# A change to a kernel

A Trainium2 kernel in Tile. Each change is traced through the code before it is run; then its result is given, and at the end why.

## The inputs

From the reference program:

~~~python
D_MODEL = 1024
BATCH = 1
SEQ = 1024
DEPTH = 1
NSA_HEADS = 8
NSA_KV_GROUPS = 2
NSA_HEAD_DIM = 64
CMP_BLOCK = 32
CMP_STRIDE = 16
CMP_HIDDEN = 128
SEL_BLOCK = 64
SEL_TOPK = 8
WINDOW = 512
Q_BLOCK = 128
GLA_HEADS = 4
GLA_DK = 64
GLA_DV = 128
GLA_CHUNK = 64
GLA_LOWRANK = 16
GLA_TAU = 16.0
D_FF = 2816
EPS = 1e-6
NEG_INF = -1e30
FORCE = 1e9
NSA_Q_W = NSA_HEADS * NSA_HEAD_DIM
NSA_KV_W = NSA_KV_GROUPS * NSA_HEAD_DIM
GLA_K_W = GLA_HEADS * GLA_DK
GLA_V_W = GLA_HEADS * GLA_DV
D_MIX = NSA_Q_W + GLA_V_W
IN_SPLITS = (NSA_Q_W, NSA_KV_W, NSA_KV_W, NSA_KV_W, NSA_KV_W, NSA_KV_W, NSA_KV_W, NSA_HEADS * 3, GLA_K_W, GLA_K_W, GLA_V_W, GLA_V_W, GLA_LOWRANK)
D_IN_PROJ = sum(IN_SPLITS)
kernel_name = 'nsa_gla_macaron_hybrid'
_drawn_inputs = setup_inputs
def setup_inputs(seed: int = 0) -> dict:
    key = jax.random.key(seed)
    ks = jax.random.split(key, 24)
    f32 = jnp.float32
    def nrm(k, shape, scale):
        return jax.random.normal(k, shape, f32) * scale
    def gain(k, n):
        return 1.0 + 0.02 * jax.random.normal(k, (DEPTH, n), f32)
    L = DEPTH
    return {
        'x': nrm(ks[0], (BATCH, SEQ, D_MODEL), 1.0),
        'ffn1_norm': gain(ks[1], D_MODEL),
        'ffn1_w_gate': nrm(ks[2], (L, D_MODEL, D_FF), D_MODEL ** -0.5),
        'ffn1_w_up': nrm(ks[3], (L, D_MODEL, D_FF), D_MODEL ** -0.5),
        'ffn1_w_down': nrm(ks[4], (L, D_FF, D_MODEL), D_FF ** -0.5),
        'mix_norm': gain(ks[5], D_MODEL),
        'w_in': nrm(ks[6], (L, D_MODEL, D_IN_PROJ), D_MODEL ** -0.5),
        'nsa_pe_k': nrm(ks[7], (L, CMP_BLOCK, NSA_HEAD_DIM), 0.02),
        'nsa_w1_k': nrm(ks[8], (L, CMP_BLOCK * NSA_HEAD_DIM, CMP_HIDDEN), (CMP_BLOCK * NSA_HEAD_DIM) ** -0.5),
        'nsa_w2_k': nrm(ks[9], (L, CMP_HIDDEN, NSA_HEAD_DIM), CMP_HIDDEN ** -0.5),
        'nsa_pe_v': nrm(ks[10], (L, CMP_BLOCK, NSA_HEAD_DIM), 0.02),
        'nsa_w1_v': nrm(ks[11], (L, CMP_BLOCK * NSA_HEAD_DIM, CMP_HIDDEN), (CMP_BLOCK * NSA_HEAD_DIM) ** -0.5),
        'nsa_w2_v': nrm(ks[12], (L, CMP_HIDDEN, NSA_HEAD_DIM), CMP_HIDDEN ** -0.5),
        'gla_w_a2': nrm(ks[13], (L, GLA_LOWRANK, GLA_K_W), GLA_LOWRANK ** -0.5),
        'gla_b_a': nrm(ks[14], (L, GLA_K_W), 0.1),
        'gla_norm': gain(ks[15], GLA_DV),
        'w_out': nrm(ks[16], (L, D_MIX, D_MODEL), D_MIX ** -0.5),
        'ffn2_norm': gain(ks[17], D_MODEL),
        'ffn2_w_gate': nrm(ks[18], (L, D_MODEL, D_FF), D_MODEL ** -0.5),
        'ffn2_w_up': nrm(ks[19], (L, D_MODEL, D_FF), D_MODEL ** -0.5),
        'ffn2_w_down': nrm(ks[20], (L, D_FF, D_MODEL), D_FF ** -0.5),
        'final_norm': 1.0 + 0.02 * jax.random.normal(ks[21], (D_MODEL,), f32),
    }
def setup_inputs(seed=0):
    import zlib
    import numpy as np
    out = dict(_drawn_inputs(seed))
    spreads = {}
    factors = {'ffn1_norm': 5.148,
     'mix_norm': 3.223,
     'nsa_pe_k': 200.0,
     'nsa_pe_v': 200.0,
     'gla_b_a': 3.404,
     'gla_norm': 21.069,
     'ffn2_norm': 29.276,
     'final_norm': 20.714}
    for name, (base, spread) in spreads.items():
        noise = np.random.default_rng([zlib.crc32(name.encode()), seed]).standard_normal(out[name].shape)
        drawn = base * np.exp(spread * noise) if base else spread * noise
        out[name] = __import__('jax').numpy.asarray(drawn.astype(out[name].dtype))
    for name, factor in factors.items():
        out[name] = (out[name] * factor).astype(out[name].dtype)
    return out
~~~

## The kernel

This version passes the check below. Parts that the changes do not touch are left out, as marked.

~~~python
from contextlib import ExitStack
import concourse.bass as bass
import concourse.tile as tile
from concourse import mybir
F32 = mybir.dt.float32
R32 = mybir.dt.float32r
BF = mybir.dt.bfloat16
I32 = mybir.dt.int32
AF = mybir.ActivationFunctionType
OP = mybir.AluOpType
AX = mybir.AxisListType
PSUM = bass.MemoryType.PSUM
D = 1024
# ... lines 14 to 31 left out
class Layer:
    def __init__(self, ctx, tc, ins, out, dbg):
        self.ctx, self.tc, self.nc = ctx, tc, tc.nc
        self.ins, self.out, self.dbg = ins, out, dbg
# ... lines 36 to 54 left out
        self.side, self.owed, self.turn = [], 0, False
# ... lines 56 to 81 left out
        if any(w is self.wtile[i] for w, _ in self.wrest):
            self.settle()
        return self.wtile[i]
    def warm(self, bank, n):
        for _ in range(n):
            self.nc.tensor.matmul(bank, self.blank, self.blank[:, None].to_broadcast([128, 4, 128]), start=True, stop=True,
                                  skip_group_check=True)
# ... lines 89 to 158 left out
    def pair(self):
        return self.pp[1].tile([128, 2, 512], F32, name="pair", tag="s", bufs=2)
    def one_bank(self, i):
        return (self.ps if i < 4 else self.pp[1]).tile([128, 512], F32, name="bank", tag=f"b{i}")
# ... lines 163 to 168 left out
    def mm3(self, ps, w, x, first, last):
        mm = self.nc.tensor.matmul
        mm(ps, w[0], x[0], start=first, stop=False, skip_group_check=True)
        mm(ps, w[0], x[1], start=False, stop=False, skip_group_check=True)
        mm(ps, w[1], x[0], start=False, stop=last, skip_group_check=True)
    def weights(self, srcs):
        self.wsrc, self.wraw, self.wtile, self.wrest, self.wnext = list(srcs), {}, {}, [], 0
# ... lines 176 to 181 left out
    def fetch(self, n=1):
        for _ in range(n):
# ... lines 184 to 186 left out
            if self.ring[self.away.get(i, i % 6)] is None and self.room(self.ringkind) < 2:
# ... lines 188 to 197 left out
    def settle(self):
        for w, raw in self.wrest:
            for j in range(2):
                self.nc.vector.tensor_tensor(w[j][:, 1], raw[:, j * 512:j * 512 + 512], w[j][:, 0].bitcast(F32), OP.subtract)
                if w is self.wtile.get(self.double):
# ... lines 203 to 205 left out
    def squares(self, st, x, ts, k, eng, first="acc"):
# ... lines 207 to 210 left out
        elif n == 1 and first == "acc":
# ... lines 212 to 225 left out
    def rms(self, st, bank=3, gap=1):
        nc = self.nc
        sums = st["sums"]
        nt = sums[0].shape[1] // 128
        ss = (self.one_bank(bank) if isinstance(bank, int) else bank[0])[:, :nt]
        for i, sq in enumerate(sums):
            for tt in range(nt):
                nc.tensor.matmul(ss[:, tt:tt + 1], sq[:, tt * 128:tt * 128 + 128], self.ones, start=(i == 0 and tt == 0),
                                 stop=(i == len(sums) - 1 and tt == nt - 1), skip_group_check=True)
# ... lines 235 to 237 left out
        nc.vector.tensor_scalar(v, ss, 1.0 / D, EPS, op0=OP.mult, op1=OP.add)
# ... lines 239 to 243 left out
        for tt in range(nt):
            nc.tensor.matmul(st["rb"][:, tt * 128:tt * 128 + 128], r[:, tt:tt + 1].to_broadcast([128, 128]),
                             self.ident, start=(tt == 0), stop=(tt == nt - 1), skip_group_check=True)
        yield
    def norm(self, st, x, h, which, half, bank=3, inplace=False, wait=0, pace=1, gap=1):
# ... lines 249 to 255 left out
    def normed(self, rb, x, h, which, half, inplace=False, pace=1):
        nc = self.nc
        ts = slice(half * 512, half * 512 + 512)
# ... lines 259 to 278 left out
    def combine(self, x, B, n0, pace=1):
        nc = self.nc
        lo, hi = slice(0, 512), slice(512, T)
# ... lines 282 to 296 left out
        for name, k0, ts in (("T2", 4, hi), ("T3", 0, hi), ("T1", 0, lo), ("T4", 4, lo)):
# ... lines 298 to 312 left out
            lows[-1] = lambda low=lows[-1], name=name, t=t: (low(), B.update({name: t}))
# ... lines 314 to 316 left out
    def ffn(self, w, B, rb, std, late, load, raws, hooks, D=0):
        nc = self.nc
        S, V, G, W, X, Y, Z, Q, L = [], {}, [], {}, {}, {}, {}, {}, {}
# ... lines 320 to 323 left out
        pd = self.dram.tile([FT, 128, 512], F32, name="pd") if D else None
        E, H = {}, []
        head = list(range(2, D)) + list(range(min(D, 2)))
        minus = lambda o, p, q: nc.vector.tensor_tensor(o, p, q, OP.subtract)
        def stock():
            if not S:
                S.extend(self.take("TA", "S", F32) for _ in range(2))
            return S
# ... lines 332 to 338 left out
        def ahead(n, parts=(0, 1)):
# ... lines 340 to 342 left out
            for i in parts:
                if 2 * j + i < D:
# ... lines 345 to 349 left out
        def early(f, q):
            return q == "A12" and f < D
        def source(f, q):
            if early(f, q):
                return E[f // 2][:, f % 2 * 512:f % 2 * 512 + 512]
            if q[0] == "S":
# ... lines 356 to 358 left out
        def ready(f, q, kinds):
            if q == "A11" and f >= std:
                V[f] = [self.take("RTA", "v", F32) for _ in range(2)]
            if q == "A12" and f >= max(std, D):
# ... lines 363 to 366 left out
            def low():
                nc.vector.tensor_tensor(t[:, 1], a, t[:, 0].bitcast(F32), OP.subtract)
                if early(f, q):
                    if f % 2:
                        n = head.index(f) // 2
                        E.pop(f // 2)
                        if n + 3 < D // 2:
                            ahead(n + 3)
                        elif n == D // 2 - 3:
# ... lines 376 to 379 left out
                if q == "S2" and f < D:
# ... lines 381 to 392 left out
        def product(f, q, b, bank, first, last, post=None, keep=False):
            def mm():
# ... lines 395 to 399 left out
                for k in range(4):
                    ks = slice(k * 128, k * 128 + 128)
# ... lines 402 to 409 left out
        def both(i, banks, post):
            def mm():
                for m, k in ((0, 0), (0, 1), (1, 0), (1, 1), (0, 2), (1, 2), (0, 3), (1, 3)):
                    ks = slice(k * 128, k * 128 + 128)
                    wt, bt = W[0, f"A{m + 1}{i + 1}"], B[f"u{i + 1}1"]
# ... lines 415 to 419 left out
            for m in range(2):
                q = f"A{m + 1}{i + 1}"
                seq.append(((0, q), lambda kinds, q=q: ready(0, q, kinds), mm if m else lambda: None, post if m else None))
        def first2():
            def mm():
                ps = [one(f) for f in (2, 3)]
                for k in range(4):
                    ks = slice(k * 128, k * 128 + 128)
# ... lines 428 to 438 left out
        def one(f):
            Z[f] = self.one_bank((f + sets[0]) % 6)
            return Z[f]
        def save(f):
            def post():
# ... lines 444 to 447 left out
                if f == D - 3 and len(H) > 1:
                    self.free(H.pop())
            return post
        def recall(f):
            if 1 < f < D:
                send(kept()[:, f % 2], pd[f])
        def weigh(f):
            if f < D and rb() is not None:
# ... lines 456 to 486 left out
        def plain(f, half):
            def gate():
# ... lines 489 to 492 left out
                if scale is not None:
# ... lines 494 to 496 left out
                if scale is not None:
# ... lines 498 to 517 left out
            for m in range(2):
                for i in range(2):
                    product(f, f"A{m + 1}{i + 1}", f"{kind}{i + 1}{half + 1}", lambda m=m: bank(m), i == 0, i == 1,
# ... lines 521 to 523 left out
        def strassen(f):
            def pair():
                if f not in X:
                    X[f], Y[f] = [self.one_bank((f - FT) % 2 * 2 + i) for i in range(2)]
                    partner(f)
                    recall(f + 1)
                return X[f]
# ... lines 531 to 534 left out
            def p1():
                st["a"] = self.nt.tile([128, 512], F32, name="hf")
                snap(st["a"], X[f])
                if f < D:
# ... lines 539 to 541 left out
            def p2():
                a = st["a"]
                t = st["t"] = extra()[1][:, f % 2]
                nc.vector.tensor_tensor(a, kept()[:, f % 2] if f < D else Z.pop(f), a, OP.add)
# ... lines 546 to 569 left out
            return {1: lambda: product(f, "A11", "11", pair, True, True, p1),
                    2: lambda: product(f, "A12", "21", z, True, True, p2),
                    6: lambda: product(f, "S2", "T2", pair, False, True, p6),
                    7: lambda: product(f, "S3", "T3", y, True, True),
                    5: lambda: product(f, "S1", "T1", pair, False, True, p5),
                    3: lambda: product(f, "S4", "22", pair, False, True, p3),
# ... lines 576 to 578 left out
        row = lambda f, i: w[f, 2, :, i * 512:i * 512 + 512]
# ... lines 580 to 584 left out
        for j, p in enumerate(zip(twos(("w", 6), lambda k: row(HK + k, 1)), opnd(6), opnd(7))):
            r = [(("R", k), [w[k, 2]]) for k in range(2 * j, min(2 * j + 2, HK))]
            loads += [r[0], *p, *r[1:]]
        for j, p in enumerate(zip(twos(("w", 3), lambda k: row(HK + k, 0)), opnd(5), opnd(4))):
# ... lines 589 to 593 left out
        def stream(room, n=99):
            while loads and n and self.room("TA") > room and (len(have) < AHEAD2 or not room):
                key, srcs = loads.pop(0)
                t = have[key] = self.take("TA", "in", F32)
                for i, src in enumerate(srcs):
# ... lines 599 to 653 left out
        def second(q, k):
            one = q in (1, 6, 5, 3)
            half, og = {1: (0, 0), 2: (0, 0), 6: (0, 1), 7: (1, 1), 5: (1, 1), 4: (0, 1), 3: (1, 0)}[q]
            ts = slice(half * 512, half * 512 + 512)
            def mm(js, ks, cs=slice(0, 512)):
                if one not in banks:
                    banks[one] = [self.one_bank(i) for i in ((0, 1, 6, 7) if one else (2, 3, 4, 5))]
                for j in js:
                    for k in ks:
                        a, b, o = a2[q, k], b2[q, k], slice(j * 128, j * 128 + 128)
                        self.mm3(banks[one][j][:, cs], (a[:, 0, o], a[:, 1, o]), (b[:, 0, cs], b[:, 1, cs]),
# ... lines 665 to 669 left out
            def store(j, cs=slice(0, 512)):
                ot, tc = og * 4 + j, slice(ts.start + cs.start, ts.start + cs.stop)
                nc.vector.scalar_tensor_tensor(x_[0][:, ot, tc], banks[one][j][:, cs], 0.25, x_[0][:, ot, tc],
# ... lines 673 to 686 left out
            if k == HK - 1:
                for cs in hooks.get("parts", (slice(0, 512),)):
                    for j in range(4):
                        seq.append((("3", j), None, lambda j=j, cs=cs: mm((j,), last, cs),
                                    lambda j=j, cs=cs: store(j, cs)))
# ... lines 692 to 696 left out
        if D:
# ... lines 698 to 700 left out
            for f in head[2 * begun:-1]:
                product(f, "A12", "21", lambda f=f: one(f), True, True, save(f))
        for f in range(std, FT):
            groups[f][1]()
            if D and f == std:
                product(head[-1], "A12", "21", lambda: one(head[-1]), True, True, save(head[-1]))
            if f > std:
                groups[f - 1][3]()
            if f >= D:
# ... lines 710 to 718 left out
        turn = len(seq)
# ... lines 720 to 738 left out
        def step(i=None):
            n = at_[0]
            key, make = seq[n][:2]
            if make and key not in made:
                kinds = "TAR" if n < turn else "TA"
                if key == self.hold and n > i:
                    return False
                if key[0] == "2":
                    if (i is None or n > i) and self.room("TA") < (6 if key[1] == 5 else 5):
                        return False
                    stream(7 if n >= turn else 4)
                elif i is not None and n > i and self.room(kinds) < 2 + self.reserve:
# ... lines 751 to 760 left out
        def go():
            for i, (key, _, mm, post) in enumerate(seq):
# ... lines 763 to 766 left out
                if i == turn:
# ... lines 768 to 773 left out
                if key[1] in gone and key[0] == (head[-1] if D and key[1] == "A12" else FT - 1):
# ... lines 775 to 782 left out
                if i == turn - 1:
                    self.free(*G, *H)
            self.free(*S, *s2.values())
        if D:
# ... lines 787 to 792 left out
    def fm(self, i, h, half, often=2, end=KT, last=KT):
        (p, start), self.begun = self.begun or (self.bank(), 0), None
        w = self.weight(i)
        for k in range(start, end):
            ks = slice(k % 4 * 128, k % 4 * 128 + 128)
# ... lines 798 to 802 left out
    def fm2(self, i, h, half):
        p, w = self.bank(), self.weight(i)
        for k in range(KT):
            wk = w[k // 4][:, 0, k % 4 * 128:k % 4 * 128 + 128]
            for n in range(2):
                self.nc.tensor.matmul(p, wk, h[half][k][:, n], start=(k + n == 0), stop=(k == KT - 1 and n == 1),
                                      skip_group_check=True)
# ... lines 810 to 815 left out
    def tm(self, p, ws, n, h, i, ks=range(KT), first=True, last=True):
        half, ts = i // 4, slice(i % 4 * 128, i % 4 * 128 + 128)
        per = 1024 // n
        mm = self.nc.tensor.matmul
        for k in ks:
            c = k % per * n
            w = self.weight(ws + k // per)[c // 512]
            c = slice(c % 512, c % 512 + n)
            a, b = h[half][k][:, 0, ts], h[half][k][:, 1, ts]
            f, l = first and k == 0, last and k == KT - 1
            mm(p, a, w[:, 0, c], start=f, stop=False, skip_group_check=True)
            mm(p, a, w[:, 1, c], start=False, stop=False, skip_group_check=True)
            mm(p, b, w[:, 0, c], start=False, stop=l, skip_group_check=True)
            if k % 2:
                self.tick()
    def gates_and_decays(self, gsT, gT, gates, la, wa, w3):
        nc = self.nc
        nc.scalar.activation(w3, wa, AF.Copy)
        nc.vector.tensor_tensor(w3[64:], wa[64:], w3[64:].bitcast(F32), OP.subtract)
        pg = self.pair()[:, 0, :256].rearrange("p (i c) -> p i c", i=8)
        for i in range(8):
            nc.tensor.transpose(pg[:, i], gT[:, i * 128:i * 128 + 128], self.ident[:32, :32])
        nc.scalar.activation(gates, pg, AF.Tanh, scale=0.5)
        nc.vector.tensor_scalar(gates, gates, 0.5, 0.5, op0=OP.mult, op1=OP.add)
        yield
        zs = []
        for j in range(4):
            if j % 2 == 0:
                pair = self.pair()
            z = pair[:, j % 2].rearrange("p (i c) -> p i c", i=2)
            for i in range(2):
                c = (2 * j + i) * 128
                nc.tensor.matmul(z[:, i], gsT[:96, c:c + 128], w3, start=(i == 0), stop=(i == 1),
                                 skip_group_check=True)
            nc.scalar.activation(la[:, 2 * j:2 * j + 2], z, AF.Abs)
            zs.append(z)
            yield
        nc.scalar.activation(la, la, AF.Exp, scale=-1.0)
        yield
        nc.scalar.activation(la, la, AF.Ln, bias=1.0)
        yield
        yield
        for j, z in enumerate(zs):
            lj = la[:, 2 * j:2 * j + 2]
            nc.vector.scalar_tensor_tensor(lj, z, 0.0, lj, op0=OP.min, op1=OP.subtract)
        yield
    def gla(self, h, qk, la, gv, wr, og_dram, one, work):
        nc, tc, ins = self.nc, self.tc, self.ins
        cg = one.tile([128, 256], F32, name="cg")
# ... lines 865 to 885 stand in the diff
            eb = work.tile([128, 2, 128], F32, name="eb", bufs=3)
            split = lambda t: t.rearrange("p a (c t) -> p a c t", c=2)
            nc.scalar.activation(split(eb), b, AF.Exp)
            ki = work.tile([128, 2, 128], F32, name="ki")
            nc.scalar.activation(split(ki), b, AF.Exp, scale=-1.0)
            bl = work.tile([128, 2, 2, 1], F32, name="bl")
            nc.vector.tensor_copy(bl, b[:, :, :, 63:64])
            es = work.tile([128, 2, 2, 64], F32, name="es")
            nc.vector.tensor_tensor(es, bl.to_broadcast([128, 2, 2, 64]), b, OP.subtract)
            nc.scalar.activation(es, es, AF.Exp)
            nc.vector.tensor_tensor(ki, qk[:, 2:4, ts], ki, OP.mult)
            kst = es.rearrange("p a c t -> p a (c t)")
            nc.vector.tensor_tensor(kst, qk[:, 2:4, ts], kst, OP.mult)
            D[i].update(eb=eb, ki=ki, kst=kst)
# ... lines 900 to 939 stand in the diff
                nc.scalar.activation(og.rearrange("p (r j) t -> p j r t", j=2)[:, j], o[j], AF.Square)
            ss = work.tile([128, 4], F32, name="ss")
            nc.vector.tensor_reduce(ss, og, AX.X, OP.add)
            nc.vector.tensor_scalar(ss, ss, 4.0 / 128, 4.0 * EPS, op0=OP.mult, op1=OP.add)
            nc.gpsimd.tensor_tensor(ss, ss, self.mhalf[:, :4], OP.pow)
            og = self.nt.tile([128, 512], F32, name="sq").rearrange("p (h t) -> p h t", h=4)
            for hd in range(4):
                nc.vector.scalar_tensor_tensor(og[:, hd], o[hd % 2][:, hd // 2], ss[:, hd:hd + 1], sg[:, hd],
                                               op0=OP.mult, op1=OP.mult)
            return og
        def out(i, og, parts):
            n = 4 // len(parts)
            ot = work.tile([128, 2, 512], R32, name="ot", bufs=1)
            for hd in range(4):
                nc.tensor.transpose(parts[hd // n][:, hd % n], og[:, hd], self.ident)
            for k, pT in enumerate(parts):
                o = ot[:, :, k * n * 128:(k + 1) * n * 128].rearrange("p s (r t) -> p s r t", r=n)
                self.split(o[:, 0], o[:, 1], pT)
            half, ts = i // 4, slice(i % 4 * 128, i % 4 * 128 + 128)
            for s in range(2):
                nc.sync.dma_start(og_dram[half][:, s, 4:8, ts],
# ... lines 961 to 975 stand in the diff
        yield
        for i in range(8):
            pr = self.one_bank(i % 2 * 2)
# ... lines 979 to 1010 stand in the diff
            if og is not None:
                out(i - 1, og, [t[:, 2:] for t in o4])
            og = finish(i, o, sg)
        self.later(4)
        yield
        out(7, og, [self.one_bank(3).rearrange("p (h t) -> p h t", h=4)])
    def compress(self, X, Kc, Vc, one):
        nc, tc, ins = self.nc, self.tc, self.ins
        for t in (Vc, Kc):
            nc.vector.memset(t.bitcast(F32), 0.0)
        W = []
        for b in range(2):
            W.append([one.tile([128, 16, 128], F32, name="w1"), one.tile([128, 64], F32, name="w2"),
                      one.tile([128, 16], F32, name="pe")])
            for t, n in zip(W[b], ("w1", "w2", "pe")):
                nc.scalar.dma_start(t, ins[n][b])
        yield
        def product(b):
            w1, _, pe = W[b]
            m = one.tile([128, 16, 128], F32, name="m", bufs=1)
            nc.gpsimd.tensor_tensor(m, w1, pe[:, :, None].to_broadcast([128, 16, 128]), OP.mult)
            return m
        m = product(0)
        yield
        for b, (w1, w2, pe) in enumerate(W):
            p = self.one_bank(3)
            pz = p[:, :126].rearrange("p (g n) -> p g n", g=2)
            pb = one.tile([128, 128], F32, name="pb", bufs=1)
            nc.vector.tensor_reduce(pb, m.rearrange("p j h -> p h j"), AX.X, OP.add)
            if b == 0:
                m = product(1)
            for j in range(16):
                nc.tensor.matmul(pz, w1[:, j], X[b][:, :, j % 8, j // 8:j // 8 + 63], start=(j == 0), stop=False,
                                 skip_group_check=True)
                if j % 8 == 7:
                    yield
            nc.tensor.matmul(p[:, 128:129], pb, self.ones, start=False, stop=True, skip_group_check=True)
            z = one.tile([128, 126], F32, name="z")
            nc.vector.tensor_copy(z, p[:, :126])
            nc.vector.tensor_scalar(z, z, p[:, 128:129], None, op0=OP.add)
            u = one.tile([128, 126], F32, name="u")
# ... lines 1052 to 1057 left out
            c = one.tile([64, 128], F32, name="c", bufs=1)
# ... lines 1059 to 1065 left out
            else:
# ... lines 1067 to 1070 left out
                for g in range(2):
                    cg = c[:63, g * 64:g * 64 + 64]
                    hi = one.tile([64, 64], R32, name="hi")
                    nc.scalar.activation(hi[:63], cg, AF.Copy)
                    for s in (slice(0, 63), slice(64, 127)):
                        nc.vector.tensor_copy(Vc[s, g, :64], hi[:63].bitcast(F32))
                        nc.vector.tensor_tensor(Vc[s, g, 64:], cg, hi[:63].bitcast(F32), OP.subtract)
    def queries(self, w, q0, h, Qfd, Q1d, K2, masks, st, early, start):
        nc, tc, ins = self.nc, self.tc, self.ins
        cm, idb, cs = masks
        nc.gpsimd.dma_start(cm, ins["c_mask"])
        nc.gpsimd.dma_start(idb, ins["c_ident"])
        nc.sync.dma_start(cs, ins["c_sel"])
        for b in range(2):
            for g in range(2):
                nc.gpsimd.dma_start(K2[b, g][64:], ins["c_kx"][b])
        for r, half in [(0, 0), (0, 1)] + [(r, half) for half in HF for r in (1, 2, 3)]:
# ... lines 1088 to 1092 left out
            bs = slice(half * 4, half * 4 + 4)
# ... lines 1094 to 1102 left out
    def keys(self, w, h, K1, K2, V, between):
        nc = self.nc
        for b in range(2):
            for half in range(2):
                ts = slice(half * 512, half * 512 + 512)
# ... lines 1108 to 1132 left out
    def compressed(self, b, Q, masks, scr, small, bank, out, pcd, seld):
        nc = self.nc
        cm, idb, cs = masks
        many = lambda t: t[:, :, None].to_broadcast([128, 8, 64])
# ... lines 1137 to 1140 left out
        nc.tensor.matmul(s, self.ident_r, Q[:, 1].bitcast(R32), start=True, stop=False,
                         skip_group_check=True)
        for r in range(4):
            nc.tensor.matmul(s[:, 2 * r:2 * r + 2], Q[:, 0, r * 128:r * 128 + 128], self.Kc, start=False, stop=(r == 3),
                             skip_group_check=True)
# ... lines 1146 to 1159 left out
        if b == 0:
            nc.vector.tensor_scalar(den, den, cs[:, 128:129], None, op0=OP.mult)
# ... lines 1162 to 1167 left out
        if b >= 4:
            t = scr[:, 512:768].rearrange("p (r g n) -> p r g n", r=2, g=2)
            pr = p.rearrange("p (r g) n -> p r g n", g=2)
            nc.gpsimd.tensor_tensor(t, pr[:, :2], pr[:, 2:], OP.add)
# ... lines 1172 to 1176 left out
            keep = cs[:, 0:64].rearrange("p (b s) -> p b s", b=4)
            add = cs[:, 64:128].rearrange("p (b s) -> p b s", b=4)
# ... lines 1179 to 1181 left out
            nc.vector.tensor_tensor(im, im, keep[:, b - 4, None, :].to_broadcast([128, 2, 16]), OP.mult)
            nc.vector.tensor_tensor(im, im, add[:, b - 4, None, :].to_broadcast([128, 2, 16]), OP.add)
# ... lines 1184 to 1190 left out
        if b >= 4:
            tri = cm[:, 256:512].rearrange("p (j i) -> p j i", i=16)[:, None].to_broadcast([128, 2, 16, 16])
            rk = word(64, 32).rearrange("p (g s) -> p g s", g=2)
            c1, c2 = [scr[:, o:o + 256].bitcast(BF).rearrange("p (g j i) -> p g j i", g=2, j=16) for o in (512, 768)]
            vi = im[:, :, None, :].to_broadcast([128, 2, 16, 16])
            vj = im[:, :, :, None].to_broadcast([128, 2, 16, 16])
# ... lines 1197 to 1225 left out
    def braid(self, chains, apart, delay):
        chains, live, wait = list(chains), {}, 0
        for _ in range(delay):
            yield
        while chains or live:
# ... lines 1231 to 1235 left out
            for slot in list(live):
# ... lines 1237 to 1241 left out
    def products(self, b, br, rs, g, Q, K1, K2, masks):
# ... lines 1243 to 1249 left out
        s = self.pair()
        if nr == 4:
            s = s.rearrange("p c (i w) -> p (c i) w", i=2)
        per = 2 if nr == 4 else 1
# ... lines 1254 to 1257 left out
        for i in range(0, nr, per):
            for m0, m in spots:
                c, o0 = i + m0 // w, m0 % w
                nc.tensor.matmul(s[:, c:c + per, o0:o0 + 128], idb, m[:, None].to_broadcast([128, per, 128]),
                                 start=True, stop=False, skip_group_check=True)
                masked |= set(range(c, c + per))
        for i, r in enumerate(rs):
            for c in range(nch):
                k0 = lo * 128 + c * w
                for j, kk in enumerate((K1, K2)):
                    nc.tensor.matmul(s[:, i + c, :w], Q[:, j, r], kk[br, g][:, k0:k0 + w],
                                     start=(j == 0 and i + c not in masked), stop=(j == 1 and i % per == per - 1),
                                     skip_group_check=True)
# ... lines 1271 to 1285 left out
    def attention(self, queries, Q, pcd, K1, K2, V, og_dram, h0, masks, first, early, keep):
        nc, tc, ins, gates, Vc = self.nc, self.tc, self.ins, self.gates, self.Vc
        with ExitStack() as ctx:
            pp = ctx.enter_context(tc.tile_pool(name="pp", bufs=PB))
            tp = ctx.enter_context(tc.tile_pool(name="tp", bufs=5))
            one = ctx.enter_context(tc.tile_pool(name="one", bufs=1))
            sp = ctx.enter_context(tc.tile_pool(name="sp", bufs=2))
            cnt = [0, 0]
            def soft(b, br, rs, g, Q):
# ... lines 1295 to 1312 left out
                def scale():
                    rd = sp.tile([128, 4], F32, name="rd", bufs=4)
                    nc.vector.reciprocal(rd[:, :nr], den[:, :nr])
                    for i, r in enumerate(rs):
                        hd = g * 4 + r
                        gt = gates[:, b, hd * 3 + 1 + br:hd * 3 + 2 + br]
# ... lines 1319 to 1328 left out
            def tiles(b, br, g, P, st):
                lo, nk = P[0]["lo"], P[0]["nk"]
                heads = [p for u in P for p in u["p"]]
                def step(k):
# ... lines 1333 to 1345 left out
                    def product():
                        if br and k == 0:
                            st["o", g] = self.pair()[:, 0] if (b, g) == ORDER[-1] else self.one_bank(2)
                            mm(st["o", g], Vc[:, g], st["pc"][:, g], start=True, stop=False, skip_group_check=True)
                        o, v = st["o", g], V[:, lo + k, 2 * br + g]
                        last = not br and k == nk - 1
                        mm(o, v, pt[:, 0], start=False, stop=False, skip_group_check=True)
                        mm(o, v, pt[:, 1], start=False, stop=last, skip_group_check=True)
# ... lines 1354 to 1359 left out
            def collect(b, g, o):
# ... lines 1361 to 1363 left out
                half, ts = b // 4, slice(b % 4 * 128, b % 4 * 128 + 128)
# ... lines 1365 to 1372 left out
            def step_ends():
                for _ in range(2 * len(ends) - 1):
                    if ends and next(ends[0][0], ends) is ends:
                        ends.pop(0)
            def first_half():
# ... lines 1378 to 1382 left out
                elif joins:
                    next(joins[0], None)
            def scores(n):
                if n >= len(units):
                    return None
                b, g, br, rs = units[n]
                if rs[0] == 0 and br:
                    i = ORDER.index((b, g)) + AHEAD
                    if i < 16:
                        Q[ORDER[i]] = queries(*ORDER[i])
                if rs[0] == 0 and br and b not in res:
                    pc = tp.tile([128, 2, 512], R32, name="pct", tag="pct", bufs=3)
                    for i in range(4):
                        nc.sync.dma_start(pc[i % 2 * 64:i % 2 * 64 + 64, i // 2].bitcast(F32),
                                          pcd[b, i // 2 * 64:i // 2 * 64 + 64, i % 2])
                    res[b] = {"pc": pc}
                return soft(b, br, rs, g, Q[b, g])
            work, done, prev, P = [], [], None, {}
            nxt = scores(0)
            for n, (b, g, br, rs) in enumerate(units):
# ... lines 1403 to 1429 left out
                nxt = scores(n + 1)
# ... lines 1431 to 1446 left out
                elif n > len(units) - WF:
# ... lines 1448 to 1452 left out
            for i, t in enumerate(work):
# ... lines 1454 to 1465 left out
    def mixer(self, x, h, w, free_x, new_x):
        nc, tc, ins = self.nc, self.tc, self.ins
# ... lines 1468 to 1472 left out
        with ExitStack() as c2:
            gp = c2.enter_context(tc.tile_pool(name="gp", bufs=1))
            la = gp.tile([128, 8, 256], F32, name="la")
            qk = gp.tile([128, 4, T], F32, name="qk")
            with ExitStack() as c1:
                one = c1.enter_context(tc.tile_pool(name="one", bufs=1))
                gsT = one.tile([96, T], R32, name="gsT")
                gT = one.tile([32, T], F32, name="gT")
                unit = one.tile([64, 1], F32, name="unit")
                nc.gpsimd.dma_start(unit, ins["c_unit"])
                X = [one.tile([128, 2, 8, 64], F32, name=f"X{b}") for b in range(2)]
                def ev(i, half, p):
                    ts = slice(half * 512, half * 512 + 512)
# ... lines 1486 to 1491 left out
                    elif i > 2:
# ... lines 1493 to 1514 left out
                for o in (0, 32, 64):
                    nc.gpsimd.dma_start(wa[o:o + 32], ins["w_a2"])
# ... lines 1517 to 1520 left out
                self.side.append(self.braid([(0, self.gates_and_decays(gsT, gT, gates, la, wa, w3)), (1, comp)], 4, 0))
# ... lines 1522 to 1526 left out
            gq = c2.enter_context(tc.tile_pool(name="gq", bufs=1))
            work = c2.enter_context(tc.tile_pool(name="work", bufs=2))
            gv = gq.tile([128, 8, 512], F32, name="gv")
            gla = self.gla(h, qk, la, gv, w + 11, og, gq, work)
            next(gla)
            for i in range(8):
                p = self.one_bank(i % 2)
                self.tm(p, w + 7, 512, h, i)
                nc.scalar.activation(gv[:, i], p, AF.Copy)
# ... lines 1536 to 1544 left out
        with ExitStack() as c3:
            kp = c3.enter_context(tc.tile_pool(name="kp", bufs=1, side="right"))
            K1 = {(b, g): kp.tile([128, T], R32, name=f"K1{b}{g}") for b in range(2) for g in range(2)}
            K2 = {(b, g): kp.tile([128, T], R32, name=f"K2{b}{g}") for b in range(2) for g in range(2)}
            vp = c3.enter_context(tc.tile_pool(name="vp", bufs=1, side="right"))
            V = vp.tile([128, 8, 4, 128], R32, name="V")
            cm = vp.tile([128, 512], BF, name="cm")
            idb = vp.tile([128, 128], BF, name="idb")
            cs = vp.tile([128, 4 * 32 + 1], F32, name="cs")
            masks = cm, idb, cs
            self.ident_r = vp.tile([128, 128], R32, name="ident_r")
            nc.gpsimd.dma_start(self.ident_r, ins["c_ident"])
# ... lines 1557 to 1561 left out
            def queries(b, g):
                t = qtile(R32).rearrange("p r s t -> p (r s t)").rearrange("p (s r t) -> p s r t", s=2, r=4)
                f = t.bitcast(F32)
                gs = slice(g * 64, g * 64 + 64)
                for ps, j, s in ((slice(0, 64), 0, 0), (slice(64, 128), 0, 1), (slice(0, 64), 1, 0)):
# ... lines 1567 to 1569 left out
                else:
                    nc.sync.dma_start(f[64:96, 1], self.qx[b, :32, g].bitcast(F32))
                    nc.sync.dma_start(f[112:, 1], self.qx[b, 48:, g].bitcast(F32))
                    nc.sync.dma_start(f[96:112, 1], seld[b - 4, :, None, g].to_broadcast([16, 4, 128]))
# ... lines 1574 to 1585 left out
            def start(half, last=None):
                if half is None:
# ... lines 1588 to 1602 left out
            def chain(n, slot):
# ... lines 1604 to 1606 left out
                if not room:
                    words = self.nt.tile([128, 512], F32, name="acc", bufs=1)
                    pairs = [self.pair() for _ in range(2)]
# ... lines 1610 to 1617 left out
                for e in c:
                    if e and n + PRE < len(EARLY):
                        load(n + PRE)
                    elif e:
                        Q.update({c: queries(*c) for c in (ORDER[:1] if n + 1 < len(EARLY) else ORDER[1:AHEAD])})
                        if n + 1 == len(EARLY):
                            for k, t in enumerate(more[0]):
# ... lines 1625 to 1627 left out
            self.away.update({w + 21: 4, w + 22: 5})
            for j in (0, 3):
                self.ring[j].sort(key=lambda s: -self.place(s))
            with tc.tile_pool(name="st", bufs=1, side="right") as st:
                self.queries(w + 15, q0, h, Qfd, Q1d, K2, masks, st, lambda: qtile(R32), start)
            part = self.dram.tile([128, 2, 512], F32, name="part")
            def between(j):
                if j == 1:
# ... lines 1636 to 1638 left out
                    for m, t in enumerate(more[1]):
                        nc.sync.dma_start(t, ins["w_out"][m, :, 512:])
                elif j == 2:
# ... lines 1642 to 1648 left out
            def early(m, k):
                if m not in ahead:
                    ahead[m] = self.one_bank(2 - 2 * m)
                ks, t, hk = slice(k * 128, k * 128 + 128), more[2][m], more[0][k]
# ... lines 1653 to 1663 left out
            for i, br in enumerate((1, 0)):
# ... lines 1665 to 1678 left out
        self.ringkind = "A"
        self.open_slots(28, "A")
        h.append([self.take("A", "h") for _ in range(KT)])
# ... lines 1682 to 1685 left out
        for k in range(0, KT, 2):
            load(0, k)
            if k == 0:
                pt = self.take("A", "part", F32)
# ... lines 1690 to 1703 left out
    def run(self, ffn=True):
        nc, tc, ins = self.nc, self.tc, self.ins
        st = [None]
# ... lines 1707 to 1721 left out
        def one(w, f, m, part=None):
# ... lines 1723 to 1725 left out
            cs = slice(0, 1024) if part is None else slice(part * 512, part * 512 + 512)
# ... lines 1727 to 2002 left out
def build(tc, ins, out, dbg=None, **kw):
    with ExitStack() as ctx:
        Layer(ctx, tc, ins, out, dbg or {}).run(**kw)
def pack(inputs):
# ... lines 2007 to 2018 left out
    at = dict(q=0, kc=512, vc=640, ks=768, vs=896, kw=1024, vw=1152, gn=1280, gq=1304, gk=1560, gv=1816,
              gr=2328, ga=2840)
# ... lines 2021 to 2023 left out
    rows = lambda c: list(c.reshape(c.shape[1] // 128, 1024 // c.shape[1], 128, c.shape[1])
                          .transpose(0, 2, 1, 3).reshape(-1, 128, 1024))
    tiles = [feat(np.concatenate([col("ga", 0, 16), zero(16), col("gn", 0, 24), zero(8)] * 2, 1))]
    tiles += [feat(col(n)) for n in ("kc", "vc")]
    tiles += [feat(col(n, o)) for n in ("gq", "gk") for o in (0, 128)]
    tiles += rows(col("gv", 0, 512)) + rows(col("gr", 0, 512))
# ... lines 2030 to 2038 left out
    both = lambda n: np.stack([a[f"nsa_{n}_k"][0], a[f"nsa_{n}_v"][0]])
# ... lines 2040 to 2053 left out
    same = (i[:, None] <= i[None]) & (i[:, None] // 64 == i[None] // 64)
# ... lines 2055 to 2085 left out
def kernel(**inputs):
# ... lines 2087 to 2090 left out
    arrays, ins = {}, {}
    for name, a in pack(inputs).items():
        arrays[f"in_{name}_dram"] = a
        ins[name] = nc.dram_tensor(f"in_{name}_dram", a.shape, mybir.dt.from_np(a.dtype),
# ... lines 2095 to 2101 left out
~~~

## The check

Each version is built for the chip and then run in the instruction-level simulator with its race detector on. The run must end, and the outputs must be finite and agree with the reference within bounds. A version can fail by a data race, a semaphore race, a deadlock, NaN or inf, wrong values, a read of memory that it has not written, or a refusal by the build. The simulator fills memory that was never written with NaN and refuses most reads of bytes that still belong to an earlier tile. Tile gives a tile its slot at its first write; tiles of one tag take their slots in the order in which the code first writes them, while other ready work may be reordered; a deadlock over slots is found when the kernel is built. The race detector takes semaphore waits and drains, with what follows from them, as order. Queue order serves between TensorE's matmuls and transposes, except in the row-tile case below; on another engine it does not order a compute instruction's write after an earlier compute instruction's read, whatever the distance. It also counts as data races, when nothing orders them, two engines on one PSUM bank and 32-partition quadrant, reads included; two matmuls from different row tiles of one tiling mode into one bank and quadrant; and two Pool instructions in which different Q7 cores both read or both write the same 16 partitions, the cores being counted from each operand's start partition. A wait on an engine's compute instruction covers its earlier compute instructions. Most reads of SBUF or PSUM bytes last written under another tensor's name are refused, padding included.

## Change 1, to the kernel above

~~~diff
--- before.py
+++ after.py
@@ -865,21 +865,25 @@
         nc.gpsimd.dma_start(cg, ins["c_gla"])
         gn = one.tile([128, 128], F32, name="gn")
         nc.gpsimd.dma_start(gn, ins["gla_norm"].to_broadcast([128, 128]))
-        triu, amask = cg[:, :128], cg[:, 128:].bitcast(I32)
-        S = [one.tile([128, 2, 256], F32, name=f"S{i}") for i in range(2)]
-        A_sb = [one.tile([128, 2, 2, 128], F32, name=f"A{i}") for i in range(2)]
+        mk = one.tile([128, 64], F32, name="mk")
+        for j in range(2):
+            nc.gpsimd.dma_start(mk[j * 64:j * 64 + 64], ins["c_gla"][:64, 128:192])
+        triu, amask = cg[:, :128], mk.bitcast(I32)
+        S = [one.tile([128, 2, 128], F32, name=f"S{i}") for i in range(2)]
+        A_sb = [one.tile([128, 2, 2, 64], F32, name=f"A{i}") for i in range(2)]
         qz = [one.tile([128, 2, 128], F32, name=f"qz{i}") for i in range(2)]
         for t in S[:1] + A_sb:
             nc.vector.memset(t, 0.0)
         rows = [slice(j * 64, j * 64 + 64) for j in range(2)]
-        def decay(i):
-            ts = slice(i * 128, i * 128 + 128)
-            st = D[i] = {"p": self.pair()}
+        def decay(i, p):
+            st = D[i] = {"p": p}
             b = st["p"][:, :, :128].rearrange("p c (a t) -> p c a t", a=2)
             for pr in range(2):
-                for c, cs in enumerate(rows):
-                    nc.tensor.matmul(b[:, c, pr], la[cs, i, pr * 128:pr * 128 + 128], triu[cs, cs],
-                                     start=(pr == 0), stop=(pr == 1), skip_group_check=True)
+                for j, s in enumerate(rows):
+                    for c, cs in enumerate(rows):
+                        o = pr * 128 + j * 64
+                        nc.tensor.matmul(b[s, c, pr], la[cs, i, o:o + 64], triu[cs, cs],
+                                         start=True, stop=True, skip_group_check=True)
             return b.rearrange("p c a t -> p a c t")
         def decay2(i, b):
             ts = slice(i * 128, i * 128 + 128)
@@ -900,40 +904,54 @@
         def decay3(i):
             ts = slice(i * 128, i * 128 + 128)
             nc.gpsimd.tensor_tensor(qz[i % 2], qk[:, 0:2, ts], D[i]["eb"], OP.mult)
-        def scores(i, p):
-            A = p[:, :, 256:].rearrange("p j (r t) -> p j r t", r=2)
-            for pr in range(2):
-                for j, s in enumerate(rows):
-                    nc.tensor.matmul(A[:, j, pr], D[i]["ki"][s, pr], qz[i % 2][s, pr], start=True, stop=True)
+        def turn(i, p):
             kp = p[:, :, 128:256]
             for pr in range(2):
                 nc.tensor.transpose(kp[:, pr], D[i]["kst"][:, pr], self.ident)
-            return A, kp
+            return kp
+        def scores(i, p):
+            A = p[:, :, 256:384].rearrange("p j (r t) -> p j r t", r=2)
+            for pr in range(2):
+                for cs in rows:
+                    for j, s in enumerate(rows):
+                        nc.tensor.matmul(A[cs, j, pr], D[i]["ki"][s, pr, cs], qz[i % 2][s, pr, cs],
+                                         start=True, stop=True, skip_group_check=True)
+            return A
         def scores2(i, A, kp):
             am = A_sb[i % 2]
-            nc.vector.copy_predicated(am, amask[:, None, None, :].to_broadcast([128, 2, 2, 128]), A)
+            nc.vector.copy_predicated(am, amask[:, None, None, :].to_broadcast([128, 2, 2, 64]), A)
             kt = work.tile([128, 2, 128], F32, name="kt")
             nc.scalar.activation(kt, kp, AF.Copy)
             D[i].update(am=am, kt=kt)
         def update(kt, v):
-            kv = self.pair().rearrange("p c (a v) -> p c a v", a=2)
+            kv = self.pair()[:, :, :256].rearrange("p c (a v) -> p c a v", a=2)
             for pr in range(2):
-                for c, cs in enumerate(rows):
-                    nc.tensor.matmul(kv[:, c, pr], kt[cs, pr], v[cs, pr * 256:pr * 256 + 256],
-                                     start=True, stop=True)
+                for j, s in enumerate(rows):
+                    for c, cs in enumerate(rows):
+                        o = pr * 128 + j * 64
+                        nc.tensor.matmul(kv[s, c, pr], kt[cs, pr, j * 64:j * 64 + 64], v[cs, 2 * o:2 * o + 128],
+                                         start=True, stop=True, skip_group_check=True)
             return kv
-        def inter(i, c, o, eb, kv):
-            cs = slice(c * 64, c * 64 + 64)
-            if i or c:
-                for pr in range(2):
-                    for j, s in enumerate(rows):
-                        nc.tensor.matmul(o[j][cs, pr], qz[i % 2][s, pr, cs], S[c][s, pr, j * 128:j * 128 + 128],
-                                         start=False, stop=(c == 1 and pr == 1), skip_group_check=True)
+        def carry(i, c, eb, kv):
             if i < 7 or c == 0:
                 for pr in range(2):
                     nc.vector.scalar_tensor_tensor(S[1 - c][:, pr], S[c][:, pr],
                                                    eb[:, pr, c * 64 + 63:c * 64 + 64], kv[:, c, pr],
                                                    op0=OP.mult, op1=OP.add)
+        def inside(i, o, am):
+            for pr in range(2):
+                for j in range(2):
+                    for cs in rows:
+                        hd = 2 * pr + j
+                        nc.tensor.matmul(o[j][cs, pr], am[cs, j, pr], gv[cs, i, hd * 128:hd * 128 + 128],
+                                         start=(pr == 0), stop=False, skip_group_check=True)
+        def inter(i, o):
+            for pr in range(2):
+                for c, cs in enumerate(rows):
+                    if i or c:
+                        for j, s in enumerate(rows):
+                            nc.tensor.matmul(o[j][cs, pr], qz[i % 2][s, pr, cs], S[c][s, pr],
+                                             start=False, stop=(pr == 1), skip_group_check=True)
         def finish(i, o, sg):
             og = self.nt.tile([128, 512], F32, name="acc", bufs=1).rearrange("p (h t) -> p h t", h=4)
             for j in range(2):
@@ -961,15 +979,15 @@
                                   ot[:, s].bitcast(F32).rearrange("p (h t) -> p h t", h=4))
         def lead():
             for i in range(2):
-                b = decay(i)
+                b = decay(i, self.pair())
                 decay2(i, b)
                 yield
                 decay3(i)
                 yield
                 yield
             p = self.pair()
-            sc = scores(0, p)
-            scores2(0, *sc)
+            kp = turn(0, p)
+            scores2(0, scores(0, p), kp)
             yield
         D, og = {}, None
         self.side.append(lead())
@@ -979,32 +997,29 @@
             cut = 4 if i < 7 else 6
             self.tm(pr, wr, 512, h, i, range(0, cut))
             self.settle()
-            p = b = sc = None
-            if i < 6:
-                b = decay(i + 2)
-                p = D[i + 2]["p"]
-            elif i < 7:
+            if i < 7:
                 p = self.pair()
-            if i < 7:
-                sc = scores(i + 1, p)
-            if b is not None:
-                decay2(i + 2, b)
-            if sc:
-                scores2(i + 1, *sc)
+                kp = turn(i + 1, p)
             eb, am = D[i]["eb"], D[i]["am"]
             kv = update(D[i]["kt"], gv[:, i])
+            carry(i, 0, eb, kv)
             o4 = [self.one_bank(1 + 2 * j).rearrange("p (h t) -> p h t", h=4) for j in range(2)]
             o = [t[:, :2] for t in o4]
-            for hd in range(4):
-                nc.tensor.matmul(o[hd % 2][:, hd // 2], am[:, hd % 2, hd // 2], gv[:, i, hd * 128:hd * 128 + 128],
-                                 start=(hd < 2), stop=False, skip_group_check=True)
-            inter(i, 0, o, eb, kv)
+            inside(i, o, am)
+            if i < 7:
+                A = scores(i + 1, p)
+            if i < 6:
+                b = decay(i + 2, p)
+                decay2(i + 2, b)
+            if i < 7:
+                scores2(i + 1, A, kp)
             self.tm(pr, wr, 512, h, i, range(cut, 8))
             sg = work.tile([128, 4, 128], F32, name="sg", bufs=1)
             p4 = pr.rearrange("p (h t) -> p h t", h=4)
             nc.scalar.activation(sg, p4, AF.Tanh, scale=0.5)
             nc.vector.scalar_tensor_tensor(sg, sg, 1.0, p4, op0=OP.add, op1=OP.mult)
-            inter(i, 1, o, eb, kv)
+            inter(i, o)
+            carry(i, 1, eb, kv)
             if i < 6:
                 decay3(i + 2)
             nc.gpsimd.tensor_tensor(sg, sg, gn[:, None, :].to_broadcast([128, 4, 128]), OP.mult)
~~~

### Trace

1. The hunks in order.
- Hunk 1: new tile `mk` [128,64], filled by two DMAs; `amask` now comes from `mk`; `S` shrinks to [128,2,128] and `A_sb` to [128,2,2,64]; `decay` takes `p` and issues eight 64×64-tile matmuls, all `start=True`.
- Hunk 2: `turn` holds the transposes into `p[:, :, 128:256]`; `scores` writes `p[:, :, 256:384]` per chunk; `update` writes `pair[:, :, :256]` per head; `carry` is split from `inter`; `inside` is new; `inter` runs both chunks.
- Hunk 3: `lead` passes `self.pair()` to `decay`, then calls `turn` before `scores`.
- Hunk 4: the loop order becomes turn, update, carry 0, inside, scores, decay, decay2, scores2, tm, inter, carry 1. It touches tag "s" (bufs=2) and banks b1, b3.

2. `mk`. Both halves receive `c_gla[:64, 128:192]`, the top-left 64×64 block of the old mask. The kernel prints `same = (i[:, None] <= i[None]) & (i//64 == ...)`, whose two diagonal blocks are equal. The line that places it in `c_gla` is left out. The two DMAs cover partitions 0..63 and 64..127, fp32 to fp32, before `copy_predicated` reads the tile under that name. Masked-out entries of `am` come from `memset(t, 0.0)` over `S[:1] + A_sb`. In `copy_predicated` the SBUF operands start at partition 0 and `A` is the only PSUM input. SBUF use falls overall.

3. `decay`. The output is `b[s, c, pr]`, in bank c and partitions of j. The operands `la[cs, ...]` and `triu[cs, cs]` start at partition 64c, so the row tile is c. Do two row tiles share a bank? Row tile 0 writes only bank 0 and row tile 1 only bank 1. Column `o = pr*128 + j*64` gives 0, 64, 128, 192, inside 256, which matches the old 128-column slice split by j. Each matmul overwrites. The Trainium skill, "PSUM — Partial Sum Buffer", states that a first matmul clears written-bits and not data, so the `kp` and `A` columns of the same banks survive.

4. `scores`. The output is `A[cs, j, pr]`, in bank j, and the operands start at partition 64j. The row tile equals the bank index again, so the two row tiles stay apart. Shapes: lhsT [64 dk, 64 keys], rhs [64 dk, 64 queries], output [64, 64]. The j and cs loops write all of [128, 2, 2, 64].

5. `update`. The output is `kv[s, c, pr]`, in bank c with row tile c. The value slice is `2*o : 2*o+128`. For (pr, j) = (0,0), (0,1), (1,0), (1,1) it starts at 0, 128, 256, 384, which is head 2pr+j times 128. `carry` reads `kv[:, c, pr]` as [128,128], matching `S[c][:, pr]`, and all 128 partitions are written.

6. Slots of tag "s". Trip 0: `p` is first written by `turn`, then `kv` by `update`, which fills both slots. Trip 1: the new `p` needs the old `p` released. Its last readers are `decay2` and `scores2` of trip 0, which depend on nothing later. The new `kv` needs `carry(0, 1, ...)`, which needs `S[1]` from carry 0 and the read of `S[0]` finished. Trip 7 takes only `kv`. No wait points forward, so no cycle forms. The rings for `eb` (3) and `kt` (2) also close: `eb` of i+2 replaces that of i−1, last read by `carry(i-1, 1)`, and `kt` of i+1 replaces that of i−1.

7. Order on `S`. Trip i: `carry(i, 0)` writes `S[1]` from `S[0]`. `inter` reads `S[0]` for c=0 and `S[1]` for c=1. `carry(i, 1)` then overwrites `S[0]`, after `inter` in program order. Trip 0 skips c=0. Trip 7 skips carry 1. The values match the old sequence, and Tile tracks these cross-engine dependencies. `qz[i % 2]` is rewritten by `decay3(i + 2)` only after `inter(i, o)`.

8. `inside`, accumulation flags. For bank `o[j]`, each quadrant pair (`cs`) gets `start=True` at pr=0 on columns 0..127. At pr=1 the bits of columns 128..255 are clear, so that matmul overwrites. The start for the second `cs` clears only quadrants 2 and 3, so chunk 0's bits remain. `inter` then adds onto set bits. The transposes in `out` to `t[:, 2:]` come after `inter`.

9. `inside`, row tiles. `matmul(o[j][cs, pr], am[cs, j, pr], gv[cs, i, ...])` has its row tile at `cs` and its column tile at `cs`. For fixed j the inner loop alternates tile (0,0), writing partitions 0..63 of bank b1, and tile (64,64), writing partitions 64..127 of the same bank. These are different row tiles in one bank. Is that counted as a race? The check counts one bank and one quadrant together, and these two use quadrants 0,1 and 2,3. Within `inside` alone no pair meets in a quadrant.

10. `inside` against `inter`. `inter` issues `matmul(o[j][cs, pr], qz[i % 2][s, pr, cs], S[c][s, pr], ...)`. Its row tile is `s`, set by j, with K=64 and M=64, the same 64×64 tiling mode as `inside`. Writers per bank and half:
- b1 (j=0), partitions 0..63: `inside` row 0, `inter` row 0.
- b1, partitions 64..127: `inside` row 64, `inter` row 0.
- b3 (j=1), partitions 0..63: `inside` row 0, `inter` row 64 (from trip 1 on).
- b3, partitions 64..127: `inside` row 64, `inter` row 64.

Two cells mix row tiles on the same bytes. Before the change the first writer used `am[:, ...]` with K=128, a different tiling mode, so this pairing is new. The Trainium skill, "PSUM — Partial Sum Buffer", warns that software must synchronize different row tiles that write one bank. The check states that queue order does not serve between two matmuls from different row tiles of one tiling mode into one bank and quadrant.

11. Does a semaphore chain order the pair? That needs an `inter` matmul, or an earlier TensorE instruction, to wait on work that itself waited on TensorE at or after `inside`. Trip 0: the first `inter` matmul (pr=0, c=1, j=0) needs `S[1]`, from `carry(0, 0)`. That carry waits on `update`, which is issued before `inside`, so it does not cover `inside`. In the old order carry 0 came after the `o` matmuls only in program order. `qz[0]` comes from `lead`. `scores(1, p)` and `decay(2, p)` need `ki`, `qz[1]` and `la`, which are all older. `decay2` and `scores2` wait on TensorE after `inside`, but no TensorE instruction of this trip reads their results.

12. The remaining route is `self.tm(pr, wr, 512, h, i, range(cut, 8))`. It writes bank `i % 2 * 2` and reads weights whose low parts `settle` wrote before `turn`. Its `tick` body is left out. On trip 7 `scores`, `decay` and their readers are all skipped, so between `inside` and `inter` only two k-steps of `tm` stand on TensorE. Those are full-row matmuls into another bank and carry no printed wait on an engine that followed `inside`. Whether intervening full-array matmuls count as order, the Trainium skill does not say; the check names only waits and drains.

13. Weighing. Shapes, indices, slots and accumulation flags closed in steps 2 to 8, so the build should succeed and the values should be right. The open fault is in steps 10 to 12: matmuls from row tiles 64 and 0 of the 64×64 mode go into bank b1, quadrants 2 and 3, with no printed wait between them. It would first be met on trip 0, at `inter` with c=1, j=0, and again on trip 7 with the least work in between. An incidental wait placed by the scheduler, or order granted across the mode change in `tm`, could hide it. The forecast is a data race.

Verdict before the run: it fails with a data race (chance of passing: 42 in 100).

### Result

The version failed with a data race.

~~~text
PsumBankConflict: PSUM bank conflict (core 0): PE WRITE(bank_6576) and the earlier PE WRITE(bank_6576) both use PSUM bank 1, partitions 64-95, and nothing orders them: the earlier instruction is PE instruction #3451 and engine PE is only synchronized with PE instructions through #3445. PSUM collision: two Tensor Engine matmuls from different row tiles (stationary operands at SBUF partitions 64 and 0, tiling mode 64x64) write the same PSUM bank quadrant (partitions 64-127 and 64-127) without ordering. The PE array runs different row tiles of one tiling mode concurrently; on trn2 this is NRT error 1004 (PSUM_COLLISION) at 4 or more fp32 columns per matmul and silently wrong sums at 1-2 columns.
Prior Instruction I-6583 :  PE Matmult out=[dt.float32@bank_6576_set+32896:[[512, 64], [1, 128]]] in=[dt.float32@gv_6244_set+262400:[[4096, 64], [1, 128]], dt.float32@A0_6254_set+16448:[[256, 64], [1, 64]]] start_tensor_calc=False stop_tensor_calc=False tile_size=(64, 64) tile_position=(64, 64) 
Current Instruction I-6645 :  PE Matmult wait:S[DVE_49]>=902 out=[dt.float32@bank_6576_set+32768:[[512, 64], [1, 128]]] in=[dt.float32@S1_6253_set:[[256, 64], [1, 128]], dt.float32@qz0_6256_set+64:[[256, 64], [1, 64]]] start_tensor_calc=False stop_tensor_calc=False tile_size=(64, 64) tile_position=(0, 64) 
~~~

## Trying a fix

Steps 10 to 12 found it: PE #3451 (I-6583) is `inside` at tile (64, 64), j=0, pr=1; I-6645 is trip 0's first `inter` matmul, tile (0, 64). Synchronization reaches only #3445. A 128-row `inside`, zero-padded across chunks, removes the clashing row tile while keeping compact `S`.

~~~diff
--- before.py
+++ after.py
@@ -871,5 +871,5 @@
         triu, amask = cg[:, :128], mk.bitcast(I32)
         S = [one.tile([128, 2, 128], F32, name=f"S{i}") for i in range(2)]
-        A_sb = [one.tile([128, 2, 2, 64], F32, name=f"A{i}") for i in range(2)]
+        A_sb = [one.tile([128, 2, 2, 128], F32, name=f"A{i}") for i in range(2)]
         qz = [one.tile([128, 2, 128], F32, name=f"qz{i}") for i in range(2)]
         for t in S[:1] + A_sb:
@@ -920,5 +920,6 @@
         def scores2(i, A, kp):
             am = A_sb[i % 2]
-            nc.vector.copy_predicated(am, amask[:, None, None, :].to_broadcast([128, 2, 2, 64]), A)
+            for cs in rows:
+                nc.vector.copy_predicated(am[cs, :, :, cs], amask[cs, None, None, :].to_broadcast([64, 2, 2, 64]), A[cs])
             kt = work.tile([128, 2, 128], F32, name="kt")
             nc.scalar.activation(kt, kp, AF.Copy)
@@ -942,8 +943,7 @@
             for pr in range(2):
                 for j in range(2):
-                    for cs in rows:
-                        hd = 2 * pr + j
-                        nc.tensor.matmul(o[j][cs, pr], am[cs, j, pr], gv[cs, i, hd * 128:hd * 128 + 128],
-                                         start=(pr == 0), stop=False, skip_group_check=True)
+                    hd = 2 * pr + j
+                    nc.tensor.matmul(o[j][:, pr], am[:, j, pr], gv[:, i, hd * 128:hd * 128 + 128],
+                                     start=(pr == 0), stop=False, skip_group_check=True)
         def inter(i, o):
             for pr in range(2):
~~~

`inside` becomes a full-array matmul, as in the passing kernel, and the 64x64 writers left in bank `o[j]` all use row tile j. `memset` leaves zero in the cross-chunk blocks of `am`, so the sums stay right. `A_sb` regains its old size, but the total stays under the old kernel's, since `S` saves 2 KiB per partition and `mk` takes 256 bytes. The risk is the two half-partition `copy_predicated` calls, or another fault that this one hid. Chance of passing: 83 in 100.

The patched version passed the check.

The run confirms that no mixed pair is left in `o[j]`: the cell b1, partitions 64..127, and the unreported b3, partitions 0..63, both go. It tests the hunks only together, and the patched version was not run on a chip. The patch cures the fault without adding a wait. It gives up the per-chunk `inside` and the smaller `A_sb`, whose cross-chunk zeros are multiplied again; the other compact pieces stay.

## Why change 1 failed

The check supplies the rule, and the message repeats it: queue order does not serve across row tiles of one tiling mode that write the same PSUM bank and quadrant. Before the change, the first writer `am[:, hd % 2, hd // 2]` spanned all 128 rows, another mode than `inter`, so queue order served. The Trainium skill, "PSUM — Partial Sum Buffer", gives error 1004 for overlapping writes of this kind on trn2; whether these overlap with `tm` between them was not run on a chip.

The trace in hindsight. Steps 10 and 11 decided it: the mixed cells, and a carry that waits on `update`, issued before `inside`.

Step 10's "on the same bytes" holds for each mixed cell as a whole, since `inter` adds onto the columns that `inside` wrote. The reported pair writes pr=1 and pr=0, columns 128..255 and 0..127, and shares bank and quadrants only, which is enough.

The doubt of steps 12 and 13 is settled for the checker: the `tm` matmuls and the left-out `tick` gave no order here. Step 2 rested on the left-out `c_gla` line; the patched version keeps `mk` and passes.

To carry over. When full-height matmuls are split into 64×64 tiles, tabulate for each PSUM bank and quadrant the row tile of every writer, whatever the columns. For each mixed cell, find a wait at or before the later matmul whose chain starts at or after the earlier matmul, give the two row tiles separate banks, or keep one of the two writers at full height, which is another tiling mode.
